# A change to a kernel

A Trainium2 kernel in raw Bass. Each change is traced through the code before it is run; then its result is given, and at the end why.

## The inputs

From the reference program:

~~~python
D_MODEL = 1024
BATCH = 1
SEQ = 512
DEPTH = 2
GRID_W = 64
CTX_LEN = 256
HEAD_DIM = 64
ROPE_BASE = 10000.0
EPS = 1e-6
NEG = -1e30
A_Q_HEADS = D_MODEL // (2 * HEAD_DIM)
A_KV_HEADS = 2
WINDOW = 128
BLOCK = 128
B_DV = 128
B_DK = 64
B_HEADS = D_MODEL // (2 * B_DV)
GATE_RANK = 16
GATE_TAU = 16.0
GLA_CHUNK = 64
C_HEADS = D_MODEL // HEAD_DIM
NA_ROWS = 8
NA_COLS = 16
NA_QCOLS = 16
NA_KCOLS = 32
D_FF = -(-8 * D_MODEL // (3 * 256)) * 256
A_Q = A_Q_HEADS * HEAD_DIM
A_KV = A_KV_HEADS * HEAD_DIM
B_QK = B_HEADS * B_DK
B_V = B_HEADS * B_DV
AB_SIZES = (A_Q, A_KV, A_KV, B_QK, B_QK, B_V, B_V, GATE_RANK, GATE_RANK)
AB_SPLITS = [int(s) for s in np.cumsum(AB_SIZES)[:-1]]
AB_IN = int(sum(AB_SIZES))
AB_OUT = A_Q + B_V
N_EVEN = (DEPTH + 1) // 2
N_ODD = DEPTH // 2
kernel_name = "hybrid_window_gla_natten_dit_block"
_drawn_inputs = setup_inputs
def setup_inputs(seed: int = 0) -> dict:
    key = jax.random.key(seed)
    ks = jax.random.split(key, 24)
    f32 = jnp.float32
    nrm = lambda k, shape, fan_in: jax.random.normal(k, shape, f32) * fan_in ** -0.5
    gain = lambda k, shape: 1.0 + 0.02 * jax.random.normal(k, shape, f32)
    return {
        "x": jax.random.normal(ks[0], (BATCH, SEQ, D_MODEL), f32),
        "c": jax.random.normal(ks[1], (BATCH, D_MODEL), f32),
        "ctx": jax.random.normal(ks[2], (BATCH, CTX_LEN, D_MODEL), f32),
        "c_ctx": jax.random.normal(ks[3], (D_MODEL,), f32),
        "w_mod": 0.5 * nrm(ks[4], (DEPTH, D_MODEL, 6 * D_MODEL), D_MODEL),
        "b_mod": 0.02 * jax.random.normal(ks[5], (DEPTH, 6 * D_MODEL), f32),
        "g_mix_pre": gain(ks[6], (DEPTH, D_MODEL)),
        "g_mix_post": gain(ks[7], (DEPTH, D_MODEL)),
        "g_ffn_pre": gain(ks[8], (DEPTH, D_MODEL)),
        "g_ffn_post": gain(ks[9], (DEPTH, D_MODEL)),
        "w_ffn_in": nrm(ks[10], (DEPTH, D_MODEL, 2 * D_FF), D_MODEL),
        "w_ffn_out": nrm(ks[11], (DEPTH, D_FF, D_MODEL), D_FF),
        "ab_w_in": nrm(ks[12], (N_EVEN, D_MODEL, AB_IN), D_MODEL),
        "ab_w_out": nrm(ks[13], (N_EVEN, AB_OUT, D_MODEL), AB_OUT),
        "a_sink": jax.random.normal(ks[14], (N_EVEN, A_Q_HEADS), f32),
        "gla_gate_f_w": nrm(ks[15], (N_EVEN, GATE_RANK, B_QK), GATE_RANK),
        "gla_gate_f_b": 0.1 * jax.random.normal(ks[16], (N_EVEN, B_QK), f32),
        "gla_gate_b_w": nrm(ks[17], (N_EVEN, GATE_RANK, B_QK), GATE_RANK),
        "gla_gate_b_b": 0.1 * jax.random.normal(ks[18], (N_EVEN, B_QK), f32),
        "gla_norm_g": gain(ks[19], (N_EVEN, B_V)),
        "na_w_in": nrm(ks[20], (N_ODD, D_MODEL, 3 * D_MODEL), D_MODEL),
        "na_w_out": nrm(ks[21], (N_ODD, D_MODEL, D_MODEL), D_MODEL),
        "na_rel_bias": 0.1 * jax.random.normal(ks[22], (N_ODD, C_HEADS, 2 * NA_ROWS - 1, 2 * NA_COLS - 1), f32),
    }
def setup_inputs(seed=0):
    import zlib
    import numpy as np
    out = dict(_drawn_inputs(seed))
    spreads = {}
    factors = {'g_mix_pre': 4.401,
     'g_mix_post': 7.03,
     'g_ffn_pre': 5.18,
     'g_ffn_post': 7.042,
     'a_sink': 64.0,
     'gla_gate_f_b': 5.285,
     'gla_gate_b_b': 6.475,
     'gla_norm_g': 8.0,
     'na_rel_bias': 8.0}
    for name, (base, spread) in spreads.items():
        noise = np.random.default_rng([zlib.crc32(name.encode()), seed]).standard_normal(out[name].shape)
        drawn = base * np.exp(spread * noise) if base else spread * noise
        out[name] = __import__('jax').numpy.asarray(drawn.astype(out[name].dtype))
    for name, factor in factors.items():
        out[name] = (out[name] * factor).astype(out[name].dtype)
    return out
~~~

## The kernel

This version passes the check below. Parts that the changes do not touch are left out, as marked.

~~~python
from contextlib import ExitStack
import numpy as np
import concourse.bass as bass
from concourse import mybir
F32, F32R, BF16 = mybir.dt.float32, mybir.dt.float32r, mybir.dt.bfloat16
ALU, ACT = mybir.AluOpType, mybir.ActivationFunctionType
AX = mybir.AxisListType.X
P = 128
D = 1024
KT = D // P
SEQ, CTX = 512, 256
LT, CT = SEQ // P, CTX // P
NT = LT + CT
TOK = SEQ + CTX
DFF = 2816
FT = DFF // P
FH = FT // 2
# ... lines 18 to 28 left out
SCALE = 0.125
RAW, RING, ACC = 3, 3, 2
BIAS_ROW = 31
BIAS_HEAD = 15 * BIAS_ROW
BIAS_PAD = 16
BIAS_RUN = 7 * BIAS_ROW + 48
L_TILES, C_TILES = list(range(LT)), list(range(LT, NT))
UNIT = 1024
# ... lines 37 to 72 left out
        src = w.rearrange("(k p) n -> p k n", p=P)
# ... lines 74 to 76 left out
    def ffn_in(name, l, js, n_mod=0):
        begin(name)
        for n, j in enumerate(js):
            fm(a["w_ffn_in"][l], [(0, j * P, P)])
            modulations(n_mod if n > 1 else 0)
            fm(a["w_ffn_in"][l], [(0, DFF + j * P, P)])
            modulations(n_mod if n else 0)
# ... lines 84 to 102 left out
    for i, part in enumerate(parts):
# ... lines 104 to 107 left out
    for half in range(2):
# ... lines 109 to 123 left out
    for half in range(2):
# ... lines 125 to 133 left out
def build(nc, a, out):
    units, start = weight_units(a)
    kind_no, n_kind = [], {"split": 0, "direct": 0, "acc": 0}
    for kind, _ in units:
# ... lines 138 to 151 left out
    def sp(name):
        return kind_no[start[name]]
# ... lines 154 to 158 left out
    with ExitStack() as ctx:
        def sb(name, shape, dt=F32, scope=ctx):
            return scope.enter_context(nc.sbuf_tensor(name, shape, dt))
        x_res = sb("x_res", [P, NT, D])
        h_hi = sb("h_hi", [P, KT, TOK], F32R)
        h_lo = sb("h_lo", [P, KT, TOK], F32R)
        w_raw = sb("w_raw", [P, RAW, UNIT])
        w_hi = sb("w_hi", [P, RING, UNIT], F32R)
        w_lo = sb("w_lo", [P, RING, UNIT], F32R)
# ... lines 168 to 175 stand in the diff
        junk = sb("junk", [P, D], BF16)
        ident = sb("ident", [P, P])
# ... lines 178 to 184 left out
        mod_col = sb("mod_col", [P, 12, 2, KT])
        pre_a = sb("pre_a", [P, 4, 2, KT])
# ... lines 187 to 197 left out
        ssq_post, ms_post, rs_post = (sb(n, [P, 24]) for n in ("ssq_post", "ms_post", "rs_post"))
# ... lines 199 to 230 left out
            y_half = sb("y_half", [P, LT, D], scope=s1)
# ... lines 232 to 235 left out
        with ExitStack() as s1:
# ... lines 237 to 239 left out
            rel = sb("rel", [P, 8, BIAS_RUN], scope=s1)
            prob1 = sb("prob1", [P, 2, 5 * P], scope=s1)
            prob1_t = sb("prob1_t", [P, 2, 5 * P], scope=s1)
        PS = ctx.enter_context(nc.psum_tensor("ps", [P, 8, 512], F32))
        def ps(bank, lo, hi, p0=0, p1=P):
            return PS[p0:p1].rearrange("p b n -> p (b n)")[:, bank * 512 + lo:bank * 512 + hi]
        def sem(name):
            return ctx.enter_context(nc.semaphore(name))
        landed = [sem(f"w_landed{i}") for i in range(RAW)]
# ... lines 249 to 255 stand in the diff
        (mod_copied, mod_turned, mod_done, mod_der) = map(sem, ("mod_copied", "mod_turned", "mod_done", "mod_der"))
        (gb_ready, gb_done) = map(sem, ("gb_ready", "gb_done"))
        (pre_ssq, pre_ms, pre_rs, pre_xs, pre_tr, pre_full, pre_hi, pre_lo) = map(sem, (
            "pre_ssq", "pre_ms", "pre_rs", "pre_xs", "pre_tr", "pre_full", "pre_hi", "pre_lo"))
        (post_y, post_ssq, post_ms, post_rs, post_n, post_x) = map(sem, (
            "post_y", "post_ssq", "post_ms", "post_rs", "post_n", "post_x"))
        (v_act, v_dve, fe_act, fe_dve, rope_m, rope_done, bo_done, fe1_act) = map(sem, (
            "v_act", "v_dve", "fe_act", "fe_dve", "rope_m", "rope_done", "bo_done", "fe1_act"))
        (ff_silu, ff_full, ff_hi, ff_lo, half_done) = map(sem, ("ff_silu", "ff_full", "ff_hi", "ff_lo", "half_done"))
        at_c, at_b = sem("at_c"), sem("at_b")
        (at_s, at_r, at_m, at_p, at_t, at_e, at_o) = map(sem, (
            "at_s", "at_r", "at_m", "at_p", "at_t", "at_e", "at_o"))
        (at_shift, at_sink, at_den, at_rinv, at_on, at_f, at_hi, at_lo) = map(sem, (
            "at_shift", "at_sink", "at_den", "at_rinv", "at_on", "at_f", "at_hi", "at_lo"))
# ... lines 270 to 278 left out
        for name, tiles in TM:
            tm_base[name] = (n, tiles)
            n += tiles - 1
        PRE = {"mix0": 0, "ffn0L": 6, "ffn0C": 10, "mix1": 12, "ffn1L": 18}
        POST = {"out0L": 0, "out0C": 4, "fo0L": 6, "fo0C": 10, "out1L": 12, "fo1L": 16}
        FI = {("fi0L", 0): 0, ("fi0L", 1): FH, "fi0C": 2 * FH, ("fi1L", 0): 4 * FH, ("fi1L", 1): 5 * FH}
        n_groups = {0: NT, 1: 2 * LT}
        STEPS = {0: attention_steps(0), 1: attention_steps(1)}
# ... lines 287 to 304 left out
        def low_part(eng, u):
# ... lines 306 to 308 left out
            if u >= RING:
                eng.wait_ge(w_used, u - RING + 1)
            eng.tensor_tensor(w_lo[:, u % RING, 0:width], w_raw[:, ring_no[raw] % RAW, 0:width],
                              w_hi[:, u % RING, 0:width].bitcast(F32), ALU.subtract).then_inc(low_ready(u)[0], 1)
        def bcast(ap, n):
            return bass.AP(ap.tensor, ap.offset, [list(x) for x in ap.ap] + [[0, n]])
        def group_out(layer, t, g, f):
            if layer == 0:
# ... lines 317 to 338 stand in the diff
        block = ctx.enter_context(nc.Block())
        @block.sync
        def _(sync):
            for dst, src in ((ident[:], a["k_ident"]), (tri[:].rearrange("p a n -> p (a n)"), a["k_tri"]),
                             (mask_in[:, 0:2 * P], a["k_window"]), (mask_in[:, 2 * P:], a["k_near"]),
                             (cos[:], a["k_cos"]), (sin[:], a["k_sin"])):
                sync.dma_start(dst, src).then_inc(consts_in, 16)
# ... lines 346 to 385 left out
        def _(pool):
# ... lines 387 to 390 left out
            def feed(s):
                while fed[0] <= s:
                    if not by_dve[fed[0]]:
                        low_part(pool, fed[0])
                    fed[0] += 1
# ... lines 396 to 400 left out
            def pre(name, i):
                n = PRE[name] + i
                root(ssq_pre[:, n:n + 1], ms_pre[:, n:n + 1], rs_pre[:, n:n + 1], D, n, pre_ssq, pre_ms, pre_rs)
            def post(name, i):
                n = POST[name] + i
                root(ssq_post[:, n:n + 1], ms_post[:, n:n + 1], rs_post[:, n:n + 1], D, n,
                     post_ssq, post_ms, post_rs)
# ... lines 408 to 413 left out
            for i in range(LT):
                post("out0L", i)
# ... lines 416 to 422 stand in the diff
            for i in range(CT):
                pre("ffn0C", i)
            feed(sp("fi0C") + RING - 1)
# ... lines 426 to 446 stand in the diff
                    pool.wait_ge(at_r, STEP0[1] + i - 1)
                pool.tensor_tensor(split(bias_m[:, i % 2, 0:len(near) * P]), run,
# ... lines 449 to 458 stand in the diff
        @block.scalar
        def _(act):
# ... lines 461 to 467 left out
            def feed(s):
                while fed[0] <= min(s, n_kind["split"] - 1):
                    u = fed[0]
                    raw = unit_of_split[u]
                    width = sum(w for _, _, w, _ in units[raw][1]) * (KT if units[raw][1][0][0] == "fm" else 1)
                    act.wait_ge(landed[ring_no[raw] % RAW], landed_value[raw])
                    if u >= RING:
                        act.wait_ge(w_used, u - RING + 1)
                    act.activation(w_hi[:, u % RING, 0:width], w_raw[:, ring_no[raw] % RAW, 0:width],
                                   ACT.Copy).then_inc(w_hi_done, 1)
                    fed[0] += 1
            def pre_square(name, i, tiles, ready):
                n = PRE[name] + i
                act.wait_ge(*ready)
# ... lines 482 to 495 stand in the diff
                    act.wait_ge(post_y, n_y[name] + i + 1)
# ... lines 497 to 503 stand in the diff
                    act.wait_ge(gb_ready, gb_base[b] + lc + 1)
                    if gb_after[b]:
                        act.wait_ge(post_n, gb_after[b])
                    act.activation(gate_b[:, lc, :], ps(4 + 2 * lc, 0, D), ACT.Copy).then_inc(gb_done, 1)
            def ffn_in(name, n_js, width, hooks=None):
                s, f0 = sp(name), FI[name]
                for j in range(n_js):
                    f = f0 + j
                    feed(s + 2 * j + RING - 1)
                    act.wait_ge(w_used, s + 2 * j + 1)
                    if f >= 2:
                        act.wait_ge(ff_full, f - 1)
                    act.activation(silu_g[:, f % 2, 0:width], ps(2 * (f % 2), 0, width), ACT.Silu)\
                        .then_inc(ff_silu, 1)
                    feed(s + 2 * j + 2 + RING - 2)
                    act.wait_ge(ff_full, f + 1)
                    act.activation(hid_hi[:, j * width:(j + 1) * width], hid_f[:, f % 2, 0:width], ACT.Copy)\
                        .then_inc(ff_hi, 1)
                    feed(s + 2 * j + 3 + RING - 2)
                    if hooks and j in hooks:
                        hooks[j]()
            def attention(layer):
# ... lines 526 to 536 left out
                def high(gi):
                    t, grp, _ = steps[8 * gi]
                    act.wait_ge(at_f, g0 + gi + 1)
                    for f in range(4):
                        dst, order = group_out(layer, t, grp, f)
                        last = act.activation(dst(h_hi), order(ps(6 + gi % 2, f * P, (f + 1) * P)), ACT.Copy)
                    last.then_inc(at_hi, 1)
                n_pairs = len(steps) // 2
                for p in range(n_pairs + 4):
# ... lines 546 to 555 stand in the diff
                    if p % 4 == 3 and p > 4:
                        high(p // 4 - 1)
# ... lines 558 to 628 left out
            for i in range(LT):
                post_square("out0L", i, KT)
# ... lines 631 to 646 stand in the diff
            hooks = {j: (lambda i=j: (post_square("fo0L", i) if i < LT else None,
                                      pre_square("mix1", i - 1, L_TILES, (post_x, POST["fo0L"] + i)) if i else None))
# ... lines 649 to 655 stand in the diff
                pre_square("mix1", LT + i, range(NT), (post_x, POST["fo0C"] + i + 1))
            feed(sp("qk1") + RING - 1)
            for i in range(16):
                s = sp("qk1") + i
                feed(s + RING - 1)
# ... lines 661 to 669 stand in the diff
                        for t in C_TILES:
                            pre_high("mix1", t, range(NT))
                else:
                    act.activation(c_k[:, i - KT, 0:SEQ], ps(bank, 0, SEQ), ACT.Copy)
                    act.activation(c_k[:, i - KT, SEQ:], ps(bank + 1, 0, CTX), ACT.Copy).then_inc(fe1_act, 1)
            gate_rows(2, 1)
            for name, tiles in (("v1L", L_TILES), ("v1C", C_TILES)):
                feed(sp(name) + KT + RING - 1)
                for i, t in enumerate(tiles):
                    wait_tm(act, name, i, KT)
                    act.activation(c_v[:, t, :], ps(2 * i, 0, D), ACT.Copy).then_inc(v_act, 1)
# ... lines 681 to 692 stand in the diff
            feed(sp(("fo1L", 1)) + FH - 1)
# ... lines 694 to 696 left out
        def _(dve):
            def pre_scale(name, i, tiles):
                n = PRE[name] + i
                dve.wait_ge(pre_rs, n + 1)
                if n >= 2:
# ... lines 702 to 755 stand in the diff
                    dve.tensor_copy(y_half[:, i, :], ps(2 * i, 0, D)).then_inc(half_done, 1)
            def add_half(name, short, k_units):
                for i in range(LT):
                    wait_tm(dve, name, i, k_units)
                    dve.wait_ge(half_done, LT * (1 + (short == "fo1L")))
                    dve.tensor_tensor(y_half[:, i, :], y_half[:, i, :], ps(2 * i, 0, D), ALU.add).then_inc(post_y, 1)
# ... lines 762 to 808 left out
            def feed(s):
                while fed[0] <= s:
                    if by_dve[fed[0]]:
                        low_part(dve, fed[0])
                    fed[0] += 1
# ... lines 814 to 929 left out
            dve.tensor_copy(par_col[:], ps(7, 0, 84)).then_inc(par_done, 1)
# ... lines 931 to 937 stand in the diff
                dve.tensor_copy(a_v[:, t, :], ps(6, t * P, (t + 1) * P)).then_inc(v_dve, 1)
            for i in range(15):
                s = sp("in0") + i
                if i < 6:
                    dst = (a_q[:, i] if i < 4 else a_k[:, i - 4])[:, 0:SEQ]
# ... lines 943 to 1017 left out
            for t in range(NT):
# ... lines 1019 to 1029 left out
                cols = slice(t * P, (t + 1) * P)
                if t:
                    dve.wait_ge(gl_lo, t)
                dve.tensor_tensor(fg.rearrange("p (h n) -> p h n", h=4),
                                  ps(6 + t % 2, 0, 512).rearrange("p (h n) -> p h n", h=4), b_o[:, :, cols],
                                  ALU.mult).then_inc(gl_full, 1)
                dve.wait_ge(gl_hi, t + 1)
                dve.tensor_tensor(h_lo[:, 4:8, cols], fg.rearrange("p (h n) -> p h n", h=4),
# ... lines 1038 to 1051 stand in the diff
            ffn_in(("fi0L", 1), FH, SEQ, {0: lambda: modulation(8), 5: lambda: modulation(9),
                                          9: lambda: modulation(10)})
# ... lines 1054 to 1057 left out
            mix1 = range(NT)
            hooks = {j: (lambda i=j: post_norm("fo0L", i, i)) for j in range(LT)}
# ... lines 1060 to 1066 stand in the diff
            feed(sp("fo0C") + FT - 1)
            for i in range(CT):
                post_norm("fo0C", i, LT + i, FT)
# ... lines 1070 to 1082 stand in the diff
            add_half(("fo1L", 1), "fo1L", FH)
            for i in range(LT):
                post_norm("fo1L", i, i)
        @block.tensor
        def _(pe):
            readers = {}
            def claim(*banks):
                for b in banks:
                    for s, v in readers.pop(b, ()):
                        pe.wait_ge(s, v)
            def read_by(banks, *who):
                for b in banks:
                    readers[b] = who
            def split_ready(s):
                pe.wait_ge(*low_ready(s))
            def product3(s, sta, mov, outs, first, last, done=None):
                order = [("hi", "hi"), ("hi", "lo"), ("lo", "hi")]
                for n, (x, y) in enumerate(order):
# ... lines 1101 to 1137 stand in the diff
                for k in range(KT):
                    pe.wait_ge(landed[ring_no[u0 + k] % RAW], landed_value[u0 + k])
                    for n in range(2):
                        mm = pe.matmul(ps(4 + n, 0, 512, 0, 2), c_col[:, k, :],
                                       w_raw[:, ring_no[u0 + k] % RAW, n * 512:(n + 1) * 512], start=k == 0, stop=k == KT - 1)
                    mm.then_inc(w_direct, 1)
# ... lines 1144 to 1150 left out
            def modulation(b):
# ... lines 1152 to 1154 left out
                for k in range(KT):
                    for v in range(2):
                        mm = pe.matmul(ps(7, 2 * k + v, 2 * k + v + 1), acc[:, v, k * P:(k + 1) * P], one_col[:],
                                       start=True, stop=True)
                mm.then_inc(mod_turned, 1)
                read_by((7,), (mod_done, b + 1))
# ... lines 1161 to 1173 stand in the diff
                    claim(4 + 2 * lc, 5 + 2 * lc)
                    for k in range(KT):
                        col = gate_col[:, j, lc, k:k + 1]
                        mm = pe.matmul(ps(4 + 2 * lc, k * P, (k + 1) * P),
                                       bass.AP(col.tensor, col.offset, [list(col.ap[0]), [0, P]]), ident[:],
# ... lines 1179 to 1188 stand in the diff
                        fm_unit(s + 2 * j + up, [(ps(bank, 0, width), col0, width)])
                        read_by((bank,), (ff_full, f + 1) if up else (ff_silu, f + 1))
                    if hooks and j in hooks:
                        hooks[j]()
            def ffn_out(name, fi, n_units, tiles, width, base):
                f0 = FI[fi]
# ... lines 1195 to 1201 stand in the diff
                def scores(pair, between):
                    todo = []
# ... lines 1204 to 1371 left out
            for t in range(NT):
# ... lines 1373 to 1388 left out
                mm.then_inc(gl_o, 1)
# ... lines 1390 to 1392 left out
                gla_turn(t)
            gate_rows(0, 2)
# ... lines 1395 to 1410 stand in the diff
            for i in range(LT):
                read_by((2 * i, 2 * i + 1), (half_done, i + 1))
# ... lines 1413 to 1426 left out
            for i in range(16):
                bank = qk_bank(i)
                if i < KT:
                    claim(bank)
                    outs = [(ps(bank, 0, SEQ), 0, SEQ)]
                else:
                    claim(bank, bank + 1)
                    pe.wait_ge(pre_lo, PRE["mix1"] + NT)
                    outs = [(ps(bank, 0, SEQ), 0, SEQ), (ps(bank + 1, 0, CTX), SEQ, CTX)]
                fm_unit(sp("qk1") + i, outs)
                read_by((bank,) if i < KT else (bank, bank + 1), (fe1_act, i + 1))
                if i == 3:
# ... lines 1439 to 1449 stand in the diff
            claim(*range(8))
# ... lines 1451 to 1462 stand in the diff
                read_by((2 * i, 2 * i + 1), (half_done, LT + i + 1))
            ffn_in(("fi1L", 1), FH, 0, SEQ)
# ... lines 1465 to 1482 left out
~~~

## The check

Each version is built for the chip and then run in the instruction-level simulator with its race detector on. The run must end, and the outputs must be finite and agree with the reference within bounds. A version can fail by a data race, a semaphore race, a deadlock, NaN or inf, wrong values, a read of memory that it has not written, or a refusal by the build. The simulator fills memory that was never written with NaN and refuses most reads of bytes that still belong to an earlier tile.

## Change 1, to the kernel above

~~~diff
--- before.py
+++ after.py
@@ -168,8 +168,9 @@
         with ExitStack() as early:
             state = sb("state", [P, 11, 4, P], scope=early)
         with ExitStack() as early:
-            sb("before", [P, 2 * D], scope=early)
+            sb("before", [P, D], scope=early)
             bias_m = sb("bias_m", [P, 2, 3 * P], scope=early)
+            rel_last = sb("rel_last", [P, 8, BIAS_RUN], scope=early)
         gate_b = sb("gate_b", [P, 2, D])
         xs = sb("xs", [P, 2, D])
         full = sb("full", [P, KT, P])
@@ -249,7 +250,7 @@
         acc_landed = [sem(f"acc_landed{i}") for i in range(ACC)]
         (consts_in, par_in, x_in, gw_zero, gw_in, rel_in, stored) = map(sem, (
             "consts_in", "par_in", "x_in", "gw_zero", "gw_in", "rel_in", "stored"))
-        w_lo_dve, w_acc = sem("w_lo_dve"), sem("w_acc")
+        w_lo_dve, w_acc, pre_half = sem("w_lo_dve"), sem("w_acc"), sem("pre_half")
         (w_hi_done, w_lo_done, w_used, w_direct, tm_done) = map(sem, (
             "w_hi_done", "w_lo_done", "w_used", "w_direct", "tm_done"))
         (small_done, par_turned, par_done, c_done) = map(sem, ("small_done", "par_turned", "par_done", "c_done"))
@@ -317,22 +318,49 @@
                 return lambda h: h[:, 4 * g + f, t * P:(t + 1) * P], lambda x: x
             return (lambda h: h[:, 4 * g + f, 0:SEQ].rearrange("p (r b c) -> p b r c", b=8, c=8)[:, 2 * t:2 * t + 2],
                     lambda x: x.rearrange("p (b r c) -> p b r c", b=2, c=8))
-        def grid_order(h, k, t):
-            return h[:, k, 0:SEQ].rearrange("p (b r c) -> p r b c", b=8, c=8)[:, 2 * t:2 * t + 2]
+        def tile_of(h, name, t):
+            if name == "mix1" and t < LT:
+                return h[:, :, 0:SEQ].rearrange("p k (b n) -> p k b n", b=8)[:, :, :, 16 * t:16 * t + 16]
+            return h[:, :, t * P:(t + 1) * P]
+        def full_tile(name, t):
+            x = full[:]
+            return x.rearrange("p k (b n) -> p k b n", b=8) if name == "mix1" and t < LT else x
+        def turned(name, t, k, n):
+            dst, src = full[:, k, :], ps(pre_bank(name, n), k * P, (k + 1) * P)
+            if name == "mix1" and t < LT:
+                return (dst.rearrange("p (b r c) -> p r b c", b=8, c=8), src.rearrange("p (r b c) -> p r b c", b=8, c=8))
+            return dst, src
         def rel_load(g, part=0):
             b, r = divmod(part, 8)
             p = 64 * b + 8 * r
             first = BIAS_PAD + (8 * g + 7) * BIAS_HEAD + (7 - r) * BIAS_ROW - 1 - 8 * b
             first = 2 * BIAS_PAD + 16 * BIAS_HEAD - 1 - (first + BIAS_RUN - 1)
-            return rel[p:p + 8], bass.AP(a["rel_rev"].tensor, first, [[1, 8], [BIAS_HEAD, 8], [1, BIAS_RUN]])
+            return (rel, rel_last)[g][p:p + 8], bass.AP(a["rel_rev"].tensor, first, [[1, 8], [BIAS_HEAD, 8], [1, BIAS_RUN]])
         gb_base, gb_after = [0, 2, 4, 5], [0, 6, 12, 16]
         gb_need = {"out0L": (1, 2), "out0C": (1, 2), "fo0L": (3, 4), "fo0C": (3, 4), "out1L": (5, 5), "fo1L": (6, 6)}
         tm_name = {"out0L": "out0L", "out0C": "out0C", "fo0C": "fo0C", "out1L": "out1L"}
         n_y = {"fo0L": 0, "fo1L": LT}
-        full_free = {"out0L": (at_f, n_groups[0]), "out0C": (at_f, n_groups[0]), "fo0L": (pre_lo, PRE["mix1"]),
-                     "fo0C": (pre_lo, PRE["mix1"] + LT), "out1L": (at_f, n_groups[0] + n_groups[1]),
-                     "fo1L": (pre_lo, PRE["ffn1L"] + LT)}
-        posts_before = {"mix0": 0, "ffn0L": 6, "ffn0C": 6, "ffn1L": 16}
+        full_free = {"out0L": (at_f, n_groups[0]), "out0C": (pre_lo, PRE["ffn0C"]), "fo0L": (pre_lo, PRE["mix1"]),
+                     "fo0C": (pre_lo, PRE["mix1"] + LT)}
+        def post_place(name, i):
+            return x_res[:, LT + i % 2, :] if name in ("out1L", "fo1L") else full[:].rearrange("p k n -> p (k n)")
+        def post_add(eng, name, i, t):
+            eng.wait_ge(post_n, POST[name] + i + 1)
+            eng.tensor_tensor(x_res[:, t, :], x_res[:, t, :], post_place(name, i), ALU.add).then_inc(post_x, 1)
+        posts_before = {"mix0": 0, "ffn0L": 4, "ffn0C": 6, "ffn1L": 0}
+        PRE_MOD = {"mix0": (0, 0), "ffn0L": (3, 1), "ffn0C": (3, 1), "mix1": (6, 2), "ffn1L": (9, 3)}
+        def pre_bank(name, n):
+            return {"mix0": 2, "ffn0L": 0}.get(name, 4) + 2 * (n % 2)
+        def tm_bank(name, i):
+            return {"out0L": (4, 6, 0, 2), "out0C": (4, 6)}.get(name, (0, 2, 4, 6))[i]
+        def free_full(eng, name, i):
+            if PRE[name] + i:
+                eng.wait_ge(pre_lo, PRE[name] + i)
+            n_post = posts_before.get(name, 10 if i < LT else 12)
+            if n_post:
+                eng.wait_ge(post_x, n_post)
+            if name == "ffn1L":
+                eng.wait_ge(at_f, n_groups[0] + n_groups[1])
         def s_cols(layer, a):
             t = STEPS[layer][a][0]
             return (len(local_tiles(t)) + CT) * P
@@ -416,7 +444,8 @@
                 feed(sp("out0C") + i + RING - 2)
             for i in range(LT):
                 pre("ffn0L", i)
-                feed(sp("out0C") + 4 + i + RING - 2)
+                if i < 3:
+                    feed(sp("out0C") + 4 + i + RING - 2)
             feed(sp(("fi0L", 0)) + RING - 1)
             for i in range(CT):
                 post("out0C", i)
@@ -426,21 +455,23 @@
             for j in range(LT + 1):
                 if j < LT:
                     post("fo0L", j)
+                    post_add(pool, "fo0L", j, j)
                 if j:
                     pre("mix1", j - 1)
+            feed(sp("qk1") + 1)
             for i in range(CT):
                 post("fo0C", i)
             for i in range(CT):
                 pre("mix1", LT + i)
-            feed(sp("v1C") + 7)
-            for i, (t, _, h) in enumerate(STEPS[1]):
+            feed(sp("out1L") + 1)
+            for i, (t, g, h) in enumerate(STEPS[1]):
                 near = local_tiles(t)
                 d0 = near[0] - t + 1
-                run = rel[:, 7 - h, BIAS_RUN - 1 - 16 * d0:BIAS_RUN - 16 * d0]
+                run = (rel, rel_last)[g][:, 7 - h, BIAS_RUN - 1 - 16 * d0:BIAS_RUN - 16 * d0]
                 run = bass.AP(run.tensor, run.offset,
                               [list(run.ap[0]), [-8, 2 * len(near)], [-BIAS_ROW, 8], [-1, 8]])
                 split = lambda x: x.rearrange("p (b r c) -> p b r c", r=8, c=8)
-                pool.wait_ge(rel_in, 16 * (32 if i >= len(STEPS[1]) // 2 else 16))
+                pool.wait_ge(rel_in, 16 * 32)
                 if i == 0:
                     pool.wait_ge(pre_tr, PRE["mix1"] + NT)
                 if i >= 2:
@@ -449,10 +480,11 @@
                                    split(near_b[:, t, d0 * P:(d0 + len(near)) * P]), ALU.add).then_inc(at_b, 1)
             feed(sp("out1L") + 7)
             feed(sp(("fi1L", 0)) + RING - 1)
-            for i in range(LT):
-                post("out1L", i)
-            for i in range(LT):
-                pre("ffn1L", i)
+            for i in range(LT + 2):
+                if i < LT:
+                    post("out1L", i)
+                if 0 < i <= LT:
+                    pre("ffn1L", i - 1)
             feed(sp(("fo1L", 1)) + FH - 1)
             for i in range(LT):
                 post("fo1L", i)
@@ -482,14 +514,17 @@
                 square(x_res[:, tiles[i], :], ssq_pre[:, n:n + 1], pre_ssq, n + 1)
             def pre_high(name, i, tiles):
                 n, t = PRE[name] + i, tiles[i]
+                lc, (b, j) = int(t >= LT), PRE_MOD[name]
+                act.wait_ge(pre_tr, n + 1)
+                free_full(act, name, i)
+                act.wait_ge(mod_der, 2 * j + 1)
+                act.wait_ge(mod_done, b + 1)
+                for k in range(1, KT, 2):
+                    last = act.activation(*turned(name, t, k, n), ACT.Identity, bias=mod_col[:, b, lc, k:k + 1], scale=pre_a[:, j, lc, k:k + 1])
+                last.then_inc(pre_half, 1)
+                act.wait_ge(pre_half, n + 1)
                 act.wait_ge(pre_full, n + 1)
-                if name == "mix1" and t < LT:
-                    for k in range(KT):
-                        last = act.activation(grid_order(h_hi, k, t), full[:, k, :].rearrange(
-                            "p (r b c) -> p r b c", b=8, c=8), ACT.Copy)
-                else:
-                    last = act.activation(h_hi[:, :, t * P:(t + 1) * P], full[:], ACT.Copy)
-                last.then_inc(pre_hi, 1)
+                act.activation(tile_of(h_hi, name, t), full_tile(name, t), ACT.Copy).then_inc(pre_hi, 1)
             def post_square(name, i, k_units=None):
                 n = POST[name] + i
                 if k_units is None:
@@ -497,7 +532,7 @@
                     src = y_half[:, i, :]
                 else:
                     wait_tm(act, tm_name[name], i, k_units)
-                    src = ps(2 * i, 0, D)
+                    src = ps(tm_bank(name, i), 0, D)
                 square(src, ssq_post[:, n:n + 1], post_ssq, n + 1)
             def gate_rows(b, n_lc):
                 for lc in range(n_lc):
@@ -546,10 +581,6 @@
                     if p < n_pairs:
                         softmax(2 * p)
                         softmax(2 * p + 1)
-                    if layer == 1 and p == n_pairs // 2 - 1:
-                        act.wait_ge(at_b, len(steps) // 2)
-                        for part in range(16):
-                            act.dma_start(*rel_load(1, part)).then_inc(rel_in, 16)
                     if p % 4 == 3 and p < n_pairs and layer == 0:
                         act.wait_ge(at_shift, p // 4 + 1)
                         act.activation(sm[:, 1, :], sm[:, 0, :], ACT.Exp).then_inc(at_sink, 1)
@@ -631,16 +662,17 @@
                 feed(sp("out0C") + i + RING - 2)
             for i in range(LT):
                 pre_square("ffn0L", i, L_TILES, (post_x, POST["out0L"] + i + 1))
-                feed(sp("out0C") + 4 + i + RING - 2)
-            feed(sp(("fi0L", 0)) + RING - 1)
+                if i < 3:
+                    feed(sp("out0C") + 4 + i + RING - 2)
+            for i in range(LT):
+                pre_high("ffn0L", i, L_TILES)
+                feed(sp(("fi0L", 0)) + i)
             for i in range(CT):
                 post_square("out0C", i, KT)
             for i in range(CT):
                 pre_square("ffn0C", i, C_TILES, (post_x, POST["out0C"] + i + 1))
-            for i in range(LT):
-                pre_high("ffn0L", i, L_TILES)
             ffn_in(("fi0L", 0), FH, SEQ,
-                   {0: lambda: [pre_high("ffn0C", i, C_TILES) for i in range(CT)], 4: lambda: gate_rows(1, 2)})
+                   {2: lambda: [pre_high("ffn0C", i, C_TILES) for i in range(CT)], 4: lambda: gate_rows(1, 2)})
             feed(sp(("fi0L", 1)) + RING - 1)
             ffn_in(("fi0L", 1), FH, SEQ)
             feed(sp("fi0C") + RING - 1)
@@ -649,7 +681,7 @@
                      for j in range(LT + 1)}
             hooks |= {6 + 2 * j: (lambda i=j: pre_high("mix1", i, L_TILES)) for j in range(LT)}
             ffn_in("fi0C", FT, CTX, hooks)
-            feed(sp("fo0C") + FT - 1)
+            feed(sp("qk1") + 1)
             for i in range(CT):
                 post_square("fo0C", i, FT)
             for i in range(CT):
@@ -661,9 +693,12 @@
                 act.wait_ge(w_used, s + 1)
                 bank = qk_bank(i)
                 if i == 0:
-                    act.dma_start(*rel_load(0)).then_inc(rel_in, 16)
-                    for other in range(1, 16):
-                        act.dma_start(*rel_load(0, other)).then_inc(rel_in, 16)
+                    for part in range(16):
+                        act.dma_start(*rel_load(0, part)).then_inc(rel_in, 16)
+                if i == KT:
+                    act.wait_ge(pre_tr, PRE["mix1"] + NT)
+                    for part in range(16):
+                        act.dma_start(*rel_load(1, part)).then_inc(rel_in, 16)
                 if i < KT:
                     act.activation(c_q[:, i, :], ps(bank, 0, SEQ), ACT.Copy, scale=SCALE).then_inc(fe1_act, 1)
                     if i == 4:
@@ -681,12 +716,13 @@
             attention(1)
             feed(sp("out1L") + 7)
             feed(sp(("fi1L", 0)) + RING - 1)
-            for i in range(LT):
-                post_square("out1L", i, KT)
-            for i in range(LT):
-                pre_square("ffn1L", i, L_TILES, (post_x, POST["out1L"] + i + 1))
-            for i in range(LT):
-                pre_high("ffn1L", i, L_TILES)
+            for i in range(LT + 3):
+                if i < LT:
+                    post_square("out1L", i, KT)
+                if 0 < i <= LT:
+                    pre_square("ffn1L", i - 1, L_TILES, (post_x, POST["out1L"] + i))
+                if i > 2:
+                    pre_high("ffn1L", i - 3, L_TILES)
             ffn_in(("fi1L", 0), FH, SEQ, {4: lambda: gate_rows(3, 1)})
             feed(sp(("fi1L", 1)) + RING - 1)
             ffn_in(("fi1L", 1), FH, SEQ)
@@ -702,54 +738,41 @@
                     dve.wait_ge(pre_tr, n - 1)
                 dve.tensor_scalar(xs[:, n % 2, :], x_res[:, tiles[i], :], rs_pre[:, n:n + 1], None,
                                   ALU.mult).then_inc(pre_xs, 1)
-            def pre_modulate(name, i, tiles, b, j):
-                n = PRE[name] + i
-                lc = int(tiles[i] >= LT)
+            def pre_modulate(name, i, tiles):
+                n, lc, (b, j) = PRE[name] + i, int(tiles[i] >= LT), PRE_MOD[name]
                 dve.wait_ge(pre_tr, n + 1)
-                if n:
-                    dve.wait_ge(pre_lo, n)
-                n_post = posts_before.get(name, 10 if i < LT else 12)
-                if n_post:
-                    dve.wait_ge(post_x, n_post)
-                dve.wait_ge(mod_der, 2 * j + 1 if j % 2 == 0 else 2 * j + 1)
+                free_full(dve, name, i)
+                dve.wait_ge(mod_der, 2 * j + 1)
                 dve.wait_ge(mod_done, b + 1)
-                for k in range(KT):
-                    last = dve.tensor_scalar(full[:, k, :], ps(4 + 2 * (n % 2), k * P, (k + 1) * P),
-                                             pre_a[:, j, lc, k:k + 1], mod_col[:, b, lc, k:k + 1], ALU.mult, ALU.add)
+                for k in range(0, KT, 2):
+                    last = dve.tensor_scalar(*turned(name, tiles[i], k, n), pre_a[:, j, lc, k:k + 1], mod_col[:, b, lc, k:k + 1], ALU.mult, ALU.add)
                 last.then_inc(pre_full, 1)
             def pre_low(name, i, tiles):
                 n, t = PRE[name] + i, tiles[i]
                 dve.wait_ge(pre_hi, n + 1)
-                if name == "mix1" and t < LT:
-                    for k in range(KT):
-                        last = dve.tensor_tensor(
-                            grid_order(h_lo, k, t), full[:, k, :].rearrange("p (r b c) -> p r b c", b=8, c=8),
-                            grid_order(h_hi, k, t).bitcast(F32), ALU.subtract)
-                else:
-                    cols = slice(t * P, (t + 1) * P)
-                    last = dve.tensor_tensor(h_lo[:, :, cols], full[:], h_hi[:, :, cols].bitcast(F32), ALU.subtract)
-                last.then_inc(pre_lo, 1)
-            def pre_rest(name, tiles, b, j, scaled=0):
+                dve.tensor_tensor(tile_of(h_lo, name, t), full_tile(name, t), tile_of(h_hi, name, t).bitcast(F32),
+                                  ALU.subtract).then_inc(pre_lo, 1)
+            def pre_rest(name, tiles, scaled=0):
                 for i in range(scaled, min(2, len(tiles))):
                     pre_scale(name, i, tiles)
                 for i in range(len(tiles)):
-                    pre_modulate(name, i, tiles, b, j)
+                    pre_modulate(name, i, tiles)
                     if 2 <= i + 2 < len(tiles):
                         pre_scale(name, i + 2, tiles)
                     pre_low(name, i, tiles)
             def post_norm(name, i, t, k_units=None):
                 n, lc = POST[name] + i, int(t >= LT)
-                src = ps(2 * i, 0, D) if k_units else y_half[:, i, :]
+                src = ps(tm_bank(name, i), 0, D) if k_units else y_half[:, i, :]
                 dve.wait_ge(post_rs, n + 1)
                 dve.wait_ge(gb_done, gb_need[name][lc])
                 if n:
                     dve.wait_ge(post_x, n)
-                dve.wait_ge(*full_free[name])
-                scaled = full[:].rearrange("p k n -> p (k n)")
-                dve.scalar_tensor_tensor(scaled, src, rs_post[:, n:n + 1], gate_b[:, lc, :], ALU.mult,
+                if name in full_free:
+                    dve.wait_ge(*full_free[name])
+                dve.scalar_tensor_tensor(post_place(name, i), src, rs_post[:, n:n + 1], gate_b[:, lc, :], ALU.mult,
                                          ALU.mult).then_inc(post_n, 1)
-                dve.wait_ge(post_n, n + 1)
-                dve.tensor_tensor(x_res[:, t, :], x_res[:, t, :], scaled, ALU.add).then_inc(post_x, 1)
+                if name != "fo0L":
+                    post_add(dve, name, i, t)
             def take_half(name, k_units):
                 for i in range(LT):
                     wait_tm(dve, name, i, k_units)
@@ -931,7 +954,7 @@
             dve.wait_ge(par_done, 2)
             modulation_rows(0)
             modulation_rows(1)
-            pre_rest("mix0", range(NT), 0, 0)
+            pre_rest("mix0", range(NT))
             accumulate(sp("v0") + KT - 1)
             wait_tm(dve, "v0", NT - 1, KT)
             for t in range(NT):
@@ -1038,14 +1061,12 @@
                                   h_hi[:, 4:8, cols].bitcast(F32), ALU.subtract).then_inc(gl_lo, 1)
             for i in range(LT):
                 post_norm("out0L", i, i, KT)
-            pre_scale("ffn0L", 0, L_TILES)
-            pre_scale("ffn0L", 1, L_TILES)
+            pre_rest("ffn0L", L_TILES)
             for i in range(CT):
                 post_norm("out0C", i, LT + i, KT)
-            pre_rest("ffn0L", L_TILES, 3, 1, scaled=2)
             for i in range(CT):
                 pre_scale("ffn0C", i, C_TILES)
-            ffn_in(("fi0L", 0), FH, SEQ, {0: lambda: pre_rest("ffn0C", C_TILES, 3, 1, scaled=2),
+            ffn_in(("fi0L", 0), FH, SEQ, {2: lambda: pre_rest("ffn0C", C_TILES, scaled=2),
                                           5: lambda: modulation(6), 9: lambda: modulation(7)})
             accumulate(sp(("fo0L", 0)) + FH - 1)
             take_half(("fo0L", 0), FH)
@@ -1060,7 +1081,7 @@
             hooks[0] = lambda: (modulation(11), post_norm("fo0L", 0, 0))
             hooks |= {4: lambda: pre_scale("mix1", 0, mix1), 5: lambda: pre_scale("mix1", 1, mix1)}
             for i in range(LT):
-                hooks[6 + 2 * i] = lambda i=i: pre_modulate("mix1", i, mix1, 6, 2)
+                hooks[6 + 2 * i] = lambda i=i: pre_modulate("mix1", i, mix1)
                 hooks[7 + 2 * i] = lambda i=i: (pre_scale("mix1", i + 2, mix1) if i + 2 < LT else None,
                                                 pre_low("mix1", i, mix1))
             ffn_in("fi0C", FT, CTX, hooks)
@@ -1070,13 +1091,20 @@
             for i in range(LT, NT):
                 pre_scale("mix1", i, mix1)
             for i in range(LT, NT):
-                pre_modulate("mix1", i, mix1, 6, 2)
+                pre_modulate("mix1", i, mix1)
                 pre_low("mix1", i, mix1)
             feed(sp("v1C") + KT - 1)
             attention(1)
-            for i in range(LT):
-                post_norm("out1L", i, i, KT)
-            pre_rest("ffn1L", L_TILES, 9, 3)
+            for i in range(LT + 3):
+                if i < LT:
+                    post_norm("out1L", i, i, KT)
+                if i > 3:
+                    pre_low("ffn1L", i - 4, L_TILES)
+                if 0 < i <= LT:
+                    pre_scale("ffn1L", i - 1, L_TILES)
+                if i > 2:
+                    pre_modulate("ffn1L", i - 3, L_TILES)
+            pre_low("ffn1L", LT - 1, L_TILES)
             ffn_in(("fi1L", 0), FH, SEQ)
             take_half(("fo1L", 0), FH)
             ffn_in(("fi1L", 1), FH, SEQ)
@@ -1101,37 +1129,51 @@
                     for o in outs:
                         mm = pe.matmul(o[0], sta(x, o), mov(y, o), start=first and n == 0, stop=last and n == 2)
                 return mm
-            def fm_unit(s, outs):
+            def fm_unit(s, outs, done=True):
                 split_ready(s)
                 w = {"hi": w_hi[:, s % RING], "lo": w_lo[:, s % RING]}
                 h = {"hi": h_hi, "lo": h_lo}
                 for k in range(KT):
                     mm = product3(s, lambda x, o: w[x][:, k * P:(k + 1) * P],
                                   lambda y, o: h[y][:, k, o[1]:o[1] + o[2]], outs, k == 0, k == KT - 1)
-                mm.then_inc(w_used, 1)
-            def tm_product(name, n_units, act, tiles, where, ready=None):
+                if done:
+                    mm.then_inc(w_used, 1)
+            def tm_product(name, n_units, act, tiles, where, ready=None, lead=0, before=None, after=None):
                 s0 = sp(name)
-                for k in range(n_units):
+                def one(k, i, t):
                     s = s0 + k
+                    w = {"hi": w_hi[:, s % RING], "lo": w_lo[:, s % RING]}
+                    for x, y in (("hi", "hi"), ("hi", "lo"), ("lo", "hi")):
+                        for o, c, n in where(i):
+                            mm = pe.matmul(o, act(x, k, t), w[y][:, c:c + n],
+                                           start=k == 0 and (x, y) == ("hi", "hi") and first_in_bank(name, i, c),
+                                           stop=k == n_units - 1 and x == "lo", skip_group_check=True)
+                    if i == len(tiles) - 1:
+                        mm.then_inc(w_used, 1)
+                    elif k == n_units - 1:
+                        mm.then_inc(tm_done, 1)
+                for i, t in enumerate(tiles) if lead else ():
+                    before(i)
+                    for k in range(lead):
+                        if i == 0:
+                            split_ready(s0 + k)
+                        one(k, i, t)
+                for k in range(lead, n_units):
                     if ready:
                         ready(k)
-                    split_ready(s)
-                    w = {"hi": w_hi[:, s % RING], "lo": w_lo[:, s % RING]}
+                    split_ready(s0 + k)
                     for i, t in enumerate(tiles):
-                        for x, y in (("hi", "hi"), ("hi", "lo"), ("lo", "hi")):
-                            for o, c, n in where(i):
-                                mm = pe.matmul(o, act(x, k, t), w[y][:, c:c + n],
-                                               start=k == 0 and (x, y) == ("hi", "hi") and first_in_bank(name, i, c),
-                                               stop=k == n_units - 1 and x == "lo", skip_group_check=True)
-                        if k == n_units - 1 and i < len(tiles) - 1:
-                            mm.then_inc(tm_done, 1)
-                    mm.then_inc(w_used, 1)
+                        if k == 0 and before:
+                            before(i)
+                        one(k, i, t)
+                    if after:
+                        after(k)
             def first_in_bank(name, i, c):
                 return not (name == "v0" and c == 0 and i not in (0, 4))
             def h_act(x, k, t):
                 return (h_hi if x == "hi" else h_lo)[:, k, t * P:(t + 1) * P]
-            def two_halves(i):
-                return [(ps(2 * i + n, 0, 512), 512 * n, 512) for n in range(2)]
+            def two_halves(name):
+                return lambda i: [(ps(tm_bank(name, i) + n, 0, 512), 512 * n, 512) for n in range(2)]
             def modulation_rows(b):
                 claim(4, 5)
                 u0 = start[("mod", b)]
@@ -1161,13 +1203,13 @@
             def pre_turn(name, tiles):
                 for i in tiles:
                     n = PRE[name] + i
-                    b = 4 + 2 * (n % 2)
+                    b = pre_bank(name, n)
                     claim(b, b + 1)
                     pe.wait_ge(pre_xs, n + 1)
                     for k in range(KT):
                         mm = pe.transpose(ps(b, k * P, (k + 1) * P), xs[:, n % 2, k * P:(k + 1) * P], ident[:])
                     mm.then_inc(pre_tr, 1)
-                    read_by((b, b + 1), (pre_full, n + 1))
+                    read_by((b, b + 1), (pre_full, n + 1), (pre_half, n + 1))
             def gate_rows(j, n_lc):
                 pe.wait_ge(mod_der, 2 * j + 2)
                 for lc in range(n_lc):
@@ -1179,10 +1221,21 @@
                                        start=True, stop=True)
                     mm.then_inc(gb_ready, 1)
                     read_by((4 + 2 * lc, 5 + 2 * lc), (gb_done, gb_base[j] + lc + 1))
-            def ffn_in(name, n_js, col0, width, hooks=None):
+            def ffn_in(name, n_js, col0, width, hooks=None, halves=None):
                 s, f0 = sp(name), FI[name]
                 for j in range(n_js):
                     f = f0 + j
+                    if j == 0 and halves:
+                        for half in range(2):
+                            pe.wait_ge(pre_lo, PRE[halves] + (half + 1) * LT // 2)
+                            for up in range(2):
+                                bank = 2 * (f % 2) + up
+                                if half == 0:
+                                    claim(bank)
+                                at, n = half * width // 2, width // 2
+                                fm_unit(s + up, [(ps(bank, at, at + n), col0 + at, n)], half == 1)
+                                read_by((bank,), (ff_full, f + 1) if up else (ff_silu, f + 1))
+                        continue
                     for up in range(2):
                         bank = 2 * (f % 2) + up
                         claim(bank)
@@ -1195,7 +1248,7 @@
                 hid = {"hi": hid_hi, "lo": hid_lo}
                 tm_product(name, n_units,
                            lambda x, k, t: hid[x][:, k * width + (t - base) * P:k * width + (t - base + 1) * P],
-                           tiles, two_halves, ready=lambda k: pe.wait_ge(ff_lo, f0 + k + 1))
+                           tiles, two_halves(name), ready=lambda k: pe.wait_ge(ff_lo, f0 + k + 1))
             def attention(layer):
                 steps, a0, g0 = STEPS[layer], STEP0[layer], GROUP0[layer]
                 prob, prob_t = ((prob0, prob0_t), (prob1, prob1_t))[layer]
@@ -1395,16 +1448,16 @@
             claim(*range(8))
             pe.wait_ge(gl_lo, NT)
             pe.wait_ge(at_lo, NT)
-            tm_product("out0L", KT, h_act, L_TILES, two_halves)
+            tm_product("out0L", KT, h_act, L_TILES, two_halves("out0L"))
             for i in range(LT):
-                read_by((2 * i, 2 * i + 1), (post_n, POST["out0L"] + i + 1))
-            claim(0, 1, 2, 3)
-            tm_product("out0C", KT, h_act, C_TILES, two_halves)
+                b = tm_bank("out0L", i)
+                read_by((b, b + 1), (post_n, POST["out0L"] + i + 1))
+            tm_product("out0C", KT, h_act, C_TILES, two_halves("out0C"), before=lambda i: claim(4 + 2 * i, 5 + 2 * i),
+                       after=lambda k: pre_turn("ffn0L", [k - 4]) if k >= 4 else None)
             for i in range(CT):
-                read_by((2 * i, 2 * i + 1), (post_n, POST["out0C"] + i + 1))
-            pre_turn("ffn0L", range(LT))
+                read_by((4 + 2 * i, 5 + 2 * i), (post_n, POST["out0C"] + i + 1))
             pe.wait_ge(pre_lo, PRE["ffn0L"] + LT)
-            ffn_in(("fi0L", 0), FH, 0, SEQ, {0: lambda: pre_turn("ffn0C", range(CT)), 4: lambda: gate_rows(1, 2),
+            ffn_in(("fi0L", 0), FH, 0, SEQ, {2: lambda: pre_turn("ffn0C", range(CT)), 4: lambda: gate_rows(1, 2),
                     5: lambda: modulation(6), 9: lambda: modulation(7)})
             claim(*range(8))
             ffn_out(("fo0L", 0), ("fi0L", 0), FH, L_TILES, SEQ, 0)
@@ -1439,11 +1492,11 @@
                     pre_turn("mix1", C_TILES)
             gate_rows(2, 1)
             claim(*range(8))
-            tm_product("v1L", KT, h_act, L_TILES, two_halves)
+            tm_product("v1L", KT, h_act, L_TILES, two_halves("v1L"))
             for i in range(LT):
                 read_by((2 * i, 2 * i + 1), (v_act, NT + i + 1))
             claim(0, 1, 2, 3)
-            tm_product("v1C", KT, h_act, C_TILES, two_halves)
+            tm_product("v1C", KT, h_act, C_TILES, two_halves("v1C"))
             for i in range(CT):
                 read_by((2 * i, 2 * i + 1), (v_act, NT + LT + i + 1))
             pe.wait_ge(fe1_act, 16)
@@ -1451,12 +1504,11 @@
             attention(1)
             claim(*range(8))
             pe.wait_ge(at_lo, n_groups[0] + n_groups[1])
-            tm_product("out1L", KT, h_act, L_TILES, two_halves)
+            tm_product("out1L", KT, h_act, L_TILES, two_halves("out1L"))
             for i in range(LT):
                 read_by((2 * i, 2 * i + 1), (post_n, POST["out1L"] + i + 1))
             pre_turn("ffn1L", range(LT))
-            pe.wait_ge(pre_lo, PRE["ffn1L"] + LT)
-            ffn_in(("fi1L", 0), FH, 0, SEQ, {4: lambda: gate_rows(3, 1)})
+            ffn_in(("fi1L", 0), FH, 0, SEQ, {4: lambda: gate_rows(3, 1)}, "ffn1L")
             claim(*range(8))
             ffn_out(("fo1L", 0), ("fi1L", 0), FH, L_TILES, SEQ, 0)
             for i in range(LT):
~~~

### Trace

**Step 1. The diff by hunk.**
- `before` shrinks to [P, D]. `bias_m` moves and `rel_last` [P, 8, BIAS_RUN] is new, all in the scope reused by `gate_b`, `xs`, `full` and `junk`.
- New semaphore `pre_half`.
- Helpers: `tile_of`, `full_tile`, `turned`, `rel_load` into two buffers, `full_free`, `post_place`, `post_add`, `PRE_MOD`, `pre_bank`, `tm_bank`, `free_full`.
- Pool: feeds moved, `post_add` for fo0L, one wait for 32 rel loads, out1L/ffn1L interleaved.
- ACT: odd slices of the modulation, ffn0L moved before the out0C squares, rel loads moved, tail interleaved.
- DVE: even slices, ffn0L before out0C, ffn0C at hook 2, skewed tail.
- PE: `tm_product` restructured, `pre_turn` inside out0C, fi1L's first j in two halves.

**Step 2. Overlaid bytes.** The new layout from the scope's start is `before` 0–4096, `bias_m` 4096–7168 (2·384·4 = 3072 B), `rel_last` 7168–15648 (BIAS_RUN = 217+48 = 265, and 8·265·4 = 8480 B). The later buffers are `gate_b` 0–8192, `xs` 8192–16384, `full` 16384–20480. So `bias_m` lies in `gate_b[:, 1]`, and `rel_last` in that row's end and in `xs`. Is row 1 still needed? `gate_rows(2, 1)` and `gate_rows(3, 1)` touch row 0 only, and row 1's last reader is `post_norm("fo0C")`. The DMA sits behind `act.wait_ge(pre_tr, PRE["mix1"] + NT)` = 18. That count needs pre_xs, then pre_rs, then the squares behind post_x 12, so both gate reads and xs reads are over. Pool's first bias write has the same wait. Total space does not grow, since 15648 is below the 22528 bytes of `state`.

**Step 3. rel contents.** Sixteen parts of 8 partitions fill each buffer. `pool.wait_ge(rel_in, 16 * 32)` asks for the full total of all 32 DMAs, so no partial count can satisfy it. ACT reaches i == KT only if PE passes `pre_turn("mix1", C_TILES)` at i == 3. That needs nothing from ACT's i = 8, so no cycle forms. The next overwrite of `xs` is ffn1L's scale, after attention(1) has consumed every bias tile; the consumer's lines are left out.

**Step 4. The split modulation.** DVE writes k = 0,2,4,6 of `full` and ACT writes k = 1,3,5,7. ACT waits its own `pre_half` n+1 and `pre_full` n+1 before copying `full` to h_hi. DVE's low part waits `pre_hi`, which follows both. Tile n+1 is written only after `pre_lo` n+1 on both engines through `free_full`. PE reclaims the banks on both `pre_full` and `pre_half`. Writers and readers are ordered.

**Step 5. Can both engines be in one bank?** k = 0..3 share bank b, so ACT (k = 1) and DVE (k = 0) read the same bank and quadrants with no order between them. The Trainium skill's PSUM page says hardware raises PSUM_COLLISION even for two reads. No bytes are written meanwhile, so this is a conflict only if the detector models read against read. The printed lines do not settle that, and it stays the main risk.

**Step 6. mix1 layout.** The old destination was `(b r c)`, rows 2t and 2t+1. The new `(b n)` with n = 64, slice 16t..16t+16, is the same two rows of 8 columns. `turned` permutes 128 source tokens (r=2, b=8, c=8) into b,r,c order, and `full_tile` reads b, n=16. The values match. Every operand has a partition dimension and three free ones, as the removed lines did.

**Step 7. out0L and out0C on PE.** out0L's tiles sit in banks 4, 6, 0, 2. out0C claims 4,5 (post_n 1) and 6,7 (post_n 2). `pre_turn("ffn0L", [k - 4])` uses banks 0,2,0,2 for n = 6..9, and the first claims need post_n 3 and 4. Does ACT's feed stall this? After square 2 it feeds out0C+3, needing unit 0 done. That needs post_n 2, already obtainable. Feed +7 needs unit 4, whose `w_used` increment comes before the turn. In the new loop, feed fi0L+0 needs unit 5, reachable after turn 0; fi0L+2 needs unit 7, after turn 2. The last, fi0L+3, needs fi0L's unit 0. PE runs that after pre_lo 10, using bank 0 and no out0C result. Pool has fed fi0L+2 by then. `ffn_in` of the weight list puts no modulation before that fourth unit. No cycle.

**Step 8. h_hi during out0C.** ffn0L writes columns 0..511 behind pre_tr 7, a transpose issued after out0L; TensorE matmuls complete in program order. out0C reads columns 512..767, so the ranges are disjoint. ffn0C writes those only at hook 2, after out0C.

**Step 9. `full` in turn.** out0C's post waits pre_lo 10, and ffn0L waits post_x 4. ffn0C waits post_x 6, fo0L waits pre_lo 12, mix1's latent tiles wait post_x 10 and fo0C waits pre_lo 16. Each value equals the count of all earlier users.

**Step 10. Pool's post_add.** Pool waits post_n 7 + j and increments post_x. DVE's next post waits post_x n before writing `full`, and its own increments resume at n = 10 behind post_x 10. Increments from two engines are therefore strictly ordered. The operands are in SBUF, legal for GpSimd. Pool already stalled in this loop on ACT's next hook, so the extra wait on DVE's hook j adds no cycle.

**Step 11. Moved feeds.** qk1+1 needs fo0C through its last but one unit, assuming qk1 follows fo0C. Pool fed none of these before the posts in the old code, so DVE serves them. out1L+1 is met by ACT's v1C feed, which reaches out1L+2.

**Step 12. The tail.** DVE at i = 3 does post 3, scale 2 (pre_tr 19) and modulate 0. PE's first turn claims 4,5 on post_n 15 and needs pre_xs 19, both earlier in DVE's order. ACT at i = 3 squares tile 3, then pre-squares tile 2, then does high 0. At i = 4, DVE's low 0 and scale 3 find pre_hi 19 and ACT's square of tile 3. The last low is outside the loop. The scratch `x_res[:, LT + i % 2]` holds dead context rows, and each post waits post_x n.

**Step 13. Halves of fi1L.** Half 0 waits pre_lo 20 and covers columns 0..255; half 1 waits 22 and covers 256..511. Half 1's start clears bits, not data, and half 0 is already complete. `w_used` moves only in half 1, once for s and once for s+1, so ACT's silu waits for whole banks.

**Step 14. mix0's banks.** They move from 4/6 to 2/4. `pre_turn` claims them; the first users of bank 2 and v0's claims are left out.

**Step 15. Weighing.** No printed wait is short and no cycle was found. The riskiest new access is ACT writing odd slices of `full`, closed by `eng.wait_ge(pre_lo, PRE[name] + i)` and the posts' waits. The simultaneous same-bank reads of step 5 and the unseen bank users of step 14 leave a data-race or conflict verdict as the second possibility. The forecast is a pass.

Verdict before the run: it passes the check (chance of passing: 75 in 100).

### Result

The version failed with a data race.

~~~text
PsumBankConflict: PSUM bank conflict (core 0): DVE READ(ps) and the earlier Activation READ(ps) both use PSUM bank 2, partitions 0-31, and nothing orders them: the earlier instruction is Activation instruction #15 and engine DVE is only synchronized with Activation instructions through #7.
Prior Instruction I-2142 : ACT Activation wait:S[mod_done]>=1 out=[dt.float32@full_set+128:[[1024, 128], [1, 128]]] in=[dt.float32@ps_set+1152:[[4096, 128], [1, 128]], dt.float32@mod_col_set+1:[[192, 128], [1, 1]], dt.float32@pre_a_set+1:[[64, 128], [1, 1]], 0] func=ActivationFunctionType.Identity 
Current Instruction I-4375 : DVE TensorScalarPtr wait:S[mod_done]>=1 out=[dt.float32@full_set:[[1024, 128], [1, 128]]] in=[dt.float32@ps_set+1024:[[4096, 128], [1, 128]], dt.float32@pre_a_set:[[64, 128], [1, 1]], dt.float32@mod_col_set:[[192, 128], [1, 1]]] op0=AluOpType.mult reverse0=False op1=AluOpType.add reverse1=False apply_transpose=False is_tensor_scalar_addr=False is_scalar_tensor_tensor=False is_tensor_tensor_scan=False negate_second_output=False 
~~~

## Trying a fix

Step 5 found this fault. The message names mix0's first tile in PSUM bank 2: DVE reads offset 1024 (`k` = 0), Activation instruction #15 reads 1152 (`k` = 1). Splitting `k` at 4 gives each engine its own bank in every `pre` phase without serialising the halves.

~~~diff
--- before.py
+++ after.py
@@ -520,5 +520,5 @@
                 act.wait_ge(mod_der, 2 * j + 1)
                 act.wait_ge(mod_done, b + 1)
-                for k in range(1, KT, 2):
+                for k in range(KT // 2, KT):
                     last = act.activation(*turned(name, t, k, n), ACT.Identity, bias=mod_col[:, b, lc, k:k + 1], scale=pre_a[:, j, lc, k:k + 1])
                 last.then_inc(pre_half, 1)
@@ -745,5 +745,5 @@
                 dve.wait_ge(mod_der, 2 * j + 1)
                 dve.wait_ge(mod_done, b + 1)
-                for k in range(0, KT, 2):
+                for k in range(KT // 2):
                     last = dve.tensor_scalar(*turned(name, tiles[i], k, n), pre_a[:, j, lc, k:k + 1], mod_col[:, b, lc, k:k + 1], ALU.mult, ALU.add)
                 last.then_inc(pre_full, 1)
~~~

With KT = 8 and four 128-column slices per bank, DVE reads only bank `b` and Activation only bank `b + 1`. Their slices of `full` stay disjoint and cover all eight. No semaphore count or space total moves, and `claim` still waits for both engines. The remaining risk is a later fault in the reordered phases or in left-out bank users, which the early stop in mix0 hid; a pass is the likelier result. Chance of passing: 80 in 100.

The patched version passed the check.

The run confirms that splitting `k` at 4 removes the unordered reads of one bank, and that none of the faults the check looks for remains; the patched version was not run on a chip. The patch cures the fault. It adds no wait and gives up only the odd and even division, while both engines still modulate each tile. A wait that ordered one engine's reads after the other's would also remove the conflict, but it would serialise the two halves of each tile. Steps 7 to 14's hunks passed together, so none is proven alone.

## Why change 1 failed

Two engines on one PSUM bank and quadrant collide, reads against reads included, unless something orders them: the check enforces this and the Trainium skill's PSUM page states it. By that page a chip raises PSUM_COLLISION, status 1004, and colliding readers mostly get wrong data. Before the change DVE alone read the turned tile from PSUM, and Activation read only the finished `full` in SBUF, behind `pre_full`.

The trace in hindsight. Step 5 found the exact place, "ACT (k = 1) and DVE (k = 0) read the same bank and quadrants with no order between them", and then set it aside as a conflict "only if the detector models read against read". That doubt was not grounds for a pass: the page cited in that step counts ScalarE-read with VectorE-read as a collision on every execute measured. The bank arithmetic was in that step too and settled the case.

Step 4's "Writers and readers are ordered" holds for the bytes of `full` and `h_hi`, but it does not reach the PSUM banks. Step 15's "No printed wait is short" passes over the two reads of step 5, between which no wait stands at all. Step 15 also called Activation's writes of odd slices of `full` the riskiest new access, though those are ordered and step 5 had already named the shared bank the main risk. Step 14's bank users outside the print play no part in the reported pair, and the patched version passed with them unchanged.

To carry over. When work on one PSUM tile is split between ScalarE and VectorE, compute the bank of each engine's slices: unless a semaphore orders them, the two engines must be in different banks or quadrants, even if both only read.
